# Hybrid layer: bidirectional gated recurrence plus dilated windowed attention, then feed-forward

A Trainium2 kernel in Tile, and a series of changes to it. Each change is traced through the code, then its result is given.

The kernel runs one layer over 512 tokens, with most dense products split into high and low float32r parts and formed by three matmuls in `mm3`. A Python `Driver` interleaves generator chains for the recurrence, the attention units and the gates with the dense matmuls, and its `Slots` counters pace the use of the shared PSUM and SBUF tiles. Attention group 0 works on token-ordered columns; `by_class` then rewrites `hh` and `hl` so that column 128r + 32b + a holds token 16a + 4b + r, which groups 1 and 2 use for their dilated windows. `combine` sends the softmax statistics of groups 1 and 2 through the DRAM tile `dst` back to token order and weighs the three groups. Waits derived from each tile's accesses, and the slots of each tag, order the engines and the DMAs.

## The inputs

The reference program's inputs, by name, type and shape:

~~~text
x: float32 [1, 512, 1024]
norm1_w: float32 [1, 1024]
w_in: float32 [1, 1024, 8736]
dn_conv_w: float32 [1, 3, 1536]
dn_a_log: float32 [1, 2, 8]
dn_dt_bias: float32 [1, 2, 8]
dn_out_norm_w: float32 [1, 64]
attn_q_norm_w: float32 [1, 64]
attn_k_norm_w: float32 [1, 64]
w_dn_out: float32 [1, 512, 1024]
w_attn_out: float32 [1, 512, 1024]
w_o: float32 [1, 1024, 1024]
norm2_w: float32 [1, 1024]
w_ffn_up: float32 [1, 1024, 5632]
ffn_conv_w: float32 [1, 3, 5632]
w_ffn_down: float32 [1, 2816, 1024]
~~~

## The kernel

This version passes the check below. Parts that the changes do not touch are left out, as marked.

~~~python
from contextlib import ExitStack
import numpy as np
import concourse.bass as bass
import concourse.bacc as bacc
import concourse.tile as tile
from concourse import mybir
from concourse.bass_utils import run_bass_kernel_spmd
F32 = mybir.dt.float32
F32R = mybir.dt.float32r
I32 = mybir.dt.int32
AF = mybir.ActivationFunctionType
ALU = mybir.AluOpType
AX = mybir.AxisListType
PSUM = bass.MemoryType.PSUM
DRAM = bass.MemoryType.DRAM
D = 1024
T = 512
KD = 8
EPS = 1e-6
NF = 22
BIG = -1e34
SLOPES = [float(np.float32(2.0) ** np.float32(-8.0 * (i + 1) / 24)) for i in range(24)]
V_N1, V_N2, V_CW, V_FCW = 0, 8, 16, 52
V_WQ, V_WK, V_ONW, V_DT, V_AL, V_END = 184, 185, 186, 187, 203, 219
C_ID, C_BO, C_CUM, C_QKM, C_END = 0, 128, 256, 512, 640
C_G0, C_G1, C_G2, C_AEND = 0, 768, 896, 928
UNITS = [(0, p) for p in range(4)] + [(g, p) for p in range(4) for g in (1, 2)]
GATES = [(n, d) for n in ("GA", "GB") for d in range(8)]
LAST = 5
SEQ = ([("K", 0), ("Q", 0), ("Q", 1), ("Q", 2), ("U", 0), ("Q", 3)] + [("V", i) for i in range(4)]
# ... lines 31 to 34 left out
LOAD, HOP, TRIP, LATE, SOON, EARLY = 4.5, 3.0, 8.0, 1.7, 0.9, 0.6
PACE = 1.0
TAIL, WARM = 2, 11
NBLK = {"K": 8, "Q": 2, "V": 2, "U": 8, "Z": 2, "YB": 1, "GB": 2, "GP": 4, "YA": 1, "GA": 2, "WO": 2}
WIDTH = {"U": 384, ("U", 0): 416}
class Stream:
    def __init__(self, drv, nc, pool, src, widths, ahead, bufs, tag, on_pool=()):
        self.drv, self.nc, self.pool, self.src, self.widths, self.ahead = drv, nc, pool, src, widths, ahead
        self.on_pool = on_pool
        self.bufs, self.tag = bufs, tag
        self.parts, self.loaded = [], []
        self.at = 0
    def load(self, upto):
        while len(self.loaded) < min(upto, len(self.widths)):
            b = len(self.loaded)
            w, wmax = self.widths[b], self.src.shape[2]
            st = self.pool.tile([128, wmax], F32, name="wst", tag="st" + self.tag, bufs=3)
            self.nc.sync.dma_start(st[:, :w], self.src[b, :, :w])
            self.loaded.append(st)
    def fetch(self, upto):
        nc = self.nc
        while len(self.parts) < min(upto, len(self.widths)):
# ... lines 57 to 61 left out
            hi = self.pool.tile([128, wmax], F32R, name="whi", tag="hi" + self.tag, bufs=self.bufs)
            lo = self.pool.tile([128, wmax], F32R, name="wlo", tag="lo" + self.tag, bufs=self.bufs)
            self.drv.S(w).activation(hi[:, :w], st[:, :w], AF.Copy)
            eng = self.drv.G if b in self.on_pool else self.drv.V
            eng(w).tensor_tensor(lo[:, :w], st[:, :w], hi[:, :w].bitcast(F32), ALU.subtract)
            self.parts.append((hi, lo))
    def block(self, ahead=None):
        self.fetch(self.at + 1 + (self.ahead if ahead is None else ahead))
        r = self.parts[self.at]
        self.parts[self.at] = None
        self.at += 1
        return r
class Tiles:
    def __init__(self, stream, per):
        self.s, self.per, self.i, self.cur = stream, per, 0, None
    def next(self):
        if self.i % self.per == 0:
            self.cur = self.s.block()
        j = (self.i % self.per) * 128
        self.i += 1
        return self.cur[0][:, j:j + 128], self.cur[1][:, j:j + 128]
class Slots:
    def __init__(self, n):
        self.t = [0.0] * n
    def ready(self, k, now):
        return len(self.t) >= k and sorted(self.t)[k - 1] <= now
    def take(self, k):
        self.t = sorted(self.t)[k:]
class Driver:
    def __init__(self, nc):
        self.nc = nc
        self.now, self.chains = 0.0, []
        self.ready = self.end = 0.0
        self.free = {"V": 0.0, "S": 0.0, "G": 0.0}
    def reset(self):
        self.now = self.ready = self.end = 0.0
        self.free = {"V": 0.0, "S": 0.0, "G": 0.0}
    def charge(self, e, us):
        t = max(self.free[e], self.ready) + us
        self.free[e] = t
        self.end = max(self.end, t)
    def V(self, n, k=1):
        self.charge("V", k * max(0.28, 0.08 + n * 1.2e-3))
        return self.nc.vector
    def S(self, n, k=1):
        self.charge("S", k * (0.2 + n * 0.83e-3))
        return self.nc.scalar
    def G(self, n):
        self.charge("G", 0.15 + n * 2.2e-3)
        return self.nc.gpsimd
    def pe(self, us):
        self.now += us
        self.ready = max(self.ready, self.now) + 0.2
        self.end = max(self.end, self.ready)
    def add(self, gen, delay=0.0):
        c = [gen, self.now + delay, True, None]
        self.chains.append(c)
        return c
    def step(self, c):
        self.ready = self.end = max(self.now, c[1])
        r = next(c[0], False)
        if r is False:
            c[2] = False
            self.chains.remove(c)
        else:
            end = max(self.end, self.now)
            late = LATE if r == "pe" else SOON if r == "soon" else None
            c[1], c[3] = (end + (r or 0.0), None) if late is None else (end + late, end + EARLY)
        self.ready = self.end = self.now
    def due(self, ahead=0.3):
        batch = False
        while True:
            d = [c for c in self.chains if c[1] <= self.now + ahead or batch and c[3] and c[3] <= self.now]
            if not d:
                return
            c = min(d, key=lambda c: c[1])
            batch = batch or c[3] is not None
            self.step(c)
    def dense(self, cost):
        self.now += cost
        self.ready = self.end = self.now
        self.due()
    def next(self):
        d = min(self.chains, key=lambda c: c[1])
        self.now = max(self.now, d[1])
        self.step(d)
    def until(self, done):
        while not done():
            self.next()
    def finish(self, c):
        self.until(lambda: not c[2])
    def room(self, slots, k=1, spare=0):
        while not slots.ready(k + spare, self.now + 0.3):
            yield 0.3
        slots.take(k)
    def need(self, slots, k=1):
        while not slots.ready(k, self.now + 0.3):
            if len(slots.t) >= k:
                self.now = max(self.now, min(sorted(slots.t)[k - 1], min([c[1] for c in self.chains], default=1e9)))
                self.due(0.0)
            else:
                self.next()
        slots.take(k)
    def give(self, slots, k=1):
        slots.t += [self.end] * k
def hybrid(tc, A, out):
    nc = tc.nc
    ctx = ExitStack()
    def pool(stack, name, side=None, **kw):
        kw.setdefault("reuse_waits", "tile")
        if side:
            kw["side"] = side
        return stack.enter_context(tc.tile_pool(name=name, bufs=1, **kw))
# ... lines 175 to 179 left out
    pd = ctx.enter_context(tc.tile_pool(name="pd", bufs=4, space=PSUM))
    pg = ctx.enter_context(tc.tile_pool(name="pg", bufs=4, space=PSUM))
    dr = ctx.enter_context(tc.tile_pool(name="dr", bufs=1, space=DRAM))
    wp = pool(ctx, "wp")
    n1ctx = ExitStack()
    def dense_ps():
        return pd.tile([128, 512], F32, name="dps", tag="d")
    def small_ps():
        return pg.tile([128, 512], F32, name="gps", tag="g")
    T2, PG, PD = Slots(6), Slots(4), Slots(4)
    def t2(name):
        return tp.tile([128, T], F32, name=name, tag="t2", bufs=6)
    def split(hi, lo, x):
        S(512).activation(hi, x, AF.Copy)
        V(512).tensor_tensor(lo, x, hi.bitcast(F32), ALU.subtract)
    def newton(y, x, tmp, scale, bias):
        n = x.shape[-1]
        V(n).tensor_scalar(x, x, scale, bias, op0=ALU.mult, op1=ALU.add)
        V(n).tensor_scalar(y.bitcast(I32), x.bitcast(I32), -0.5, float(0x5f3759df), op0=ALU.mult, op1=ALU.add)
        for _ in range(3):
            V(n).tensor_mul(tmp, x, y)
            V(n).scalar_tensor_tensor(tmp, tmp, -0.5, y, op0=ALU.mult, op1=ALU.mult)
            V(n).scalar_tensor_tensor(y, tmp, 1.5, y, op0=ALU.add, op1=ALU.mult)
    vec = cp.tile([128, V_END], F32, name="vec")
    con = cp.tile([128, C_END], F32, name="con")
    ident = con[:, C_ID:C_ID + 128]
    nc.sync.dma_start(vec, A["vec"])
    ones = cp.tile([128, 128], F32, name="ones")
    nc.gpsimd.memset(ones, 1.0)
    ws = Stream(drv, nc, wp, A["wa"], [WIDTH.get(x, WIDTH.get(x[0], 512)) for x in SEQ for _ in range(NBLK[x[0]])], 3, 5, "a",
                {b for b, n in enumerate(n for n, _ in SEQ for _ in range(NBLK[n])) if n in ("U", "Q", "V", "Z", "GA", "GB", "GP")})
    wt = Tiles(ws, 4)
    hh, hl = [None] * KD, [None] * KD
    flags = {}
    def parts(k, n):
        hh[k] = cp.tile([128, T], F32R, name="h" + n, tag=f"hh{k}")
        hl[k] = cp.tile([128, T], F32R, name="l" + n, tag=f"hl{k}")
    def hidden(k, xk):
        parts(k, "h")
        w = vec[:, V_N1 + k:V_N1 + k + 1]
        nc.scalar.activation(hh[k], xk, AF.Copy, scale=w)
        nc.vector.scalar_tensor_tensor(hl[k], xk, w, hh[k].bitcast(F32), op0=ALU.mult, op1=ALU.subtract)
    tokens = lambda x: x.rearrange("p (a b r) -> p r b a", b=4, r=4)
    classes_of = lambda x: x.rearrange("p (r b a) -> p r b a", r=4, b=4)
    used = []
    def by_classes():
        xr = []
        for k in range(KD):
            while len(xr) < min(k + 2, KD):
                yield from drv.room(T2)
                xr.append(t2("xk"))
                nc.sync.dma_start(xr[-1], A["xt"][:, len(xr) - 1, :])
            while k not in used:
                yield 0.3
            drv.add(by_class(k, xr[k]), -2.0)
    def by_class(k, xk):
        w = vec[:, V_N1 + k:V_N1 + k + 1]
        V(512).scalar_tensor_tensor(xk, xk, w, rstd_[0], op0=ALU.mult, op1=ALU.mult)
        yield -2.0
        parts(k, "r")
        xo = tokens(xk)
        ho, lo = (classes_of(a) for a in (hh[k], hl[k]))
        S(1024).activation(ho, xo, AF.Copy)
        yield -2.0
        V(900).tensor_tensor(lo, xo, ho.bitcast(F32), ALU.subtract)
        drv.give(T2)
        flags["class", k] = True
        if k == 2:
            flags["rewrite"] = True
        if k == KD - 1:
            del flags["rewrite"]
    acc = cp.tile([128, T], F32, name="acc", tag="rstd")
    def mm3(ps, wh, wl, xh, xl, first, last):
        nc.tensor.matmul(ps, wh, xh, start=first, stop=False)
        nc.tensor.matmul(ps, wh, xl, start=False, stop=False)
        nc.tensor.matmul(ps, wl, xh, start=False, stop=last)
    kps = [dense_ps() for _ in range(4)]
    warm = small_ps()
    for _ in range(WARM):
        nc.tensor.matmul(warm[:, 0:128], ones, ones, start=True, stop=True)
    xs = []
    def load_x(upto):
        while len(xs) < min(upto, KD):
            xs.append(t2("xk"))
            nc.sync.dma_start(xs[-1], A["xt"][:, len(xs) - 1, :])
    load_x(1)
    ws.load(1)
    load_x(2)
    for k in range(KD):
        xk = xs[k]
        ws.fetch(min(k + 2, 8))
        load_x(k + 3)
        hidden(k, xk)
        sq = acc if k == 0 else t2("sq")
        nc.scalar.activation(sq, xk, AF.Square)
        if k:
            nc.gpsimd.tensor_tensor(acc, acc, sq, ALU.add)
        if k == 5:
            nc.sync.dma_start(con, A["con"])
        if k == KD - 1:
            ws.fetch(9)
        wh, wl = ws.block(0)
        for m in range(4):
            c = slice(m * 128, m * 128 + 128)
            mm3(kps[m], wh[:, c], wl[:, c], hh[k], hl[k], k == 0, k == KD - 1)
    drv.reset()
    drv.need(PD, 4)
    rtok = cp.tile([128, 2, 4], F32, name="rtok")
    rtmp = cp.tile([128, 2, 4], F32, name="rtmp")
    rstd_ = []
    def rownorm():
# ... lines 291 to 304 left out
        rstd_.append(cp.tile([128, T], F32, name="rstd", tag="rstd"))
# ... lines 306 to 308 left out
    wqk = cp.tile([128, 1], F32, name="wqk")
    nc.vector.scalar_tensor_tensor(wqk, vec[:, V_WQ:V_WQ + 1], 0.125, vec[:, V_WK:V_WK + 1],
                                   op0=ALU.mult, op1=ALU.mult)
    onwh = cp.tile([128, 1], F32, name="onwh")
# ... lines 313 to 316 left out
    kq = nb.tile([128, 4, 4, 2, 2, 64], F32, name="kq", tag="a")
    cx = nb.tile([128, 2, 4, 8, 64], F32, name="cx", tag="b")
    kt = nb.tile([128, 4, 512], F32, name="kt", tag="c")
    sm = n1.tile([128, 13, 64], F32, name="sm")
    egd = n1.tile([128, 2, 4, 2, 4], F32, name="egd")
    na = n1.tile([128, 2, 8], F32, name="na")
    def cm_dense(rhs_h, rhs_l, n, ps=None):
        if ps is None:
            drv.need(PD)
            ps = dense_ps()
        for k in range(n):
            wh, wl = wt.next()
            mm3(ps, wh, wl, rhs_h(k), rhs_l(k), k == 0, k == n - 1)
            drv.dense(0.695)
        return ps
    def h_dense(ps=None):
        return cm_dense(lambda k: hh[k], lambda k: hl[k], KD, ps)
    def pair_dense():
        drv.need(PD, 2)
        ps = [dense_ps(), dense_ps()]
        for k0 in (0, 4):
            for i in range(2):
                wh, wl = ws.block()
                for k in range(k0, k0 + 4):
                    drv.until(lambda: ("class", k) in flags)
                    c = slice((k - k0) * 128, (k - k0) * 128 + 128)
                    mm3(ps[i], wh[:, c], wl[:, c], hh[k], hl[k], k == 0, k == KD - 1)
                    drv.dense(0.695)
        return ps
    def conv(src, w0, scale_bc):
        w = [vec[:, w0 + i:w0 + i + 1] for i in range(3)]
        pre = t2("pre")
        V(512).tensor_tensor(pre, src, scale_bc, ALU.mult)
        yield pre
        y = t2("cy")
        S(512).activation(y, pre, AF.Copy, scale=w[1])
        yield y
        V(512).scalar_tensor_tensor(y[:, 1:], pre[:, :-1], w[0], y[:, 1:], op0=ALU.mult, op1=ALU.add)
        V(512).scalar_tensor_tensor(y[:, :-1], pre[:, 1:], w[2], y[:, :-1], op0=ALU.mult, op1=ALU.add)
        yield y
    def begin(gen):
        c = drv.add(gen)
        drv.step(c)
    done = {"Q": 0, "K": 0, "V": 0}
    def qkv_tile(n, m, dst, ps, slots):
        while not rstd_:
            yield 0.3
# ... lines 364 to 382 left out
    DIAG = ((0, 0), (1, 1), (0, 1), (1, 0))
    HALF = [slice(0, 64), slice(64, 128)]
# ... lines 385 to 392 left out
    pre0 = n1.tile([128, 2048], F32, name="pre0", tag="tmp")
    ab = pre0[:, 0:128].rearrange("p (s c) -> p s c", s=4)
    def decays():
# ... lines 396 to 401 left out
        for f in range(2):
            for hf in range(2):
                d = f ^ hf
                P = HALF[hf]
# ... lines 406 to 458 left out
        for hf in range(2):
            yield
            nc.sync.dma_start(dgd[:, :, hf].rearrange("f s (h t) -> (f s) h t", h=8), gT[:, hf * 64:hf * 64 + 64])
    def sumsq(ps, dst):
        yield from drv.room(T2)
        sq = t2("sq")
        S(512).activation(sq, ps, AF.Square)
        yield
        V(512).tensor_reduce(dst, h8(sq), axis=AX.X, op=ALU.add)
        drv.give(T2)
    ssk = sm[:, SSK].rearrange("p (a s h) -> p a s h", a=2, s=4)
    rq, rk, xk_ = sm[:, RK, 0:32], sm[:, RK, 32:64], sm[:, SSK, 32:64]
    def transposes(src):
        ps = small_ps()
        for p in range(4):
            nc.tensor.transpose(ps[:, p * 128:p * 128 + 128], src(p).rearrange("p f t -> p (f t)"), ident)
        pe(0.6)
        return ps
# ... lines 477 to 489 left out
    def q_norms():
# ... lines 491 to 512 left out
        for i, own in ((PRE, 0), (POST, 1)):
            G(64).memset(sm[:, i], 1.0)
            for f in range(2):
                P = HALF[f ^ own]
# ... lines 517 to 521 left out
    qd = rp.tile([128, 2, 4, 8, 64], F32, name="qd", tag="a")
    vt = rp.tile([128, 4, 512], F32, name="vt")
    actx = ExitStack()
    ap_ = pool(actx, "att", "right")
    acon = ap_.tile([128, C_AEND], F32, name="acon")
    dgd = dr.tile([2, 4, 2, T], F32, name="dgd")
    daw = dr.tile([4, 24, 128], F32, name="daw")
    dob = dr.tile([4, 128, T], F32, name="dob")
    dog = dr.tile([4, 128, T], F32, name="dog")
    dst = dr.tile([4, 2, T, 4], F32, name="dst")
    ogs, stats, obs_, spilled = {}, {}, [], []
    def att_dense(g, p, before):
# ... lines 534 to 538 left out
        def mm(i, k):
            wh, wl = parts[k]
            c = slice(i * 128, i * 128 + 128)
            mm3(pss[i][:, :width], hh[k][:, c], hl[k][:, c], wh[:, 0:width], wl[:, 0:width], k == 0, k == KD - 1)
            drv.dense(0.53)
# ... lines 544 to 555 left out
        for i in range(4):
            for k in range(KD - TAIL, KD):
                mm(i, k)
            if i == 0:
                before()
                qk = ap_.tile([128, 4, 256], F32, name="qk", tag="qk", bufs=1)
                v = ap_.tile([128, 5, 128], F32, name="v", tag="v", bufs=2)
# ... lines 563 to 569 left out
            else:
                r = rtok[:, 0, i:i + 1]
                S(256).activation(qk[:, i], ps[:, 0:256], AF.Copy, scale=r)
                S(128).activation(v[0:64, i + 1, :], ps[64:128, 256:384], AF.Copy, scale=r[64:128])
                S(128).activation(v[64:128, i, :], ps[0:64, 256:384], AF.Copy, scale=r[0:64])
            if first:
                for h in range(2):
                    f, n = (1, 7 - 2 * i - h) if i > 1 else (0, 2 * i + h)
                    S(32).activation(ab[HALF[f], n], ps[HALF[h], 384:416], AF.Copy, scale=r[HALF[h]])
            drv.give(PD)
        if first:
            flags["ab"] = True
        used.extend((KD - 2, KD - 1))
        return qk, v
    def att_norms(u, qk):
        g, p = UNITS[u]
        if g == 0:
            stats[p] = ap_.tile([128, 3, 4, 2, 2], F32, name="stat", tag="stat", bufs=4)
        yield from drv.room(T2, 2)
        ss = ap_.tile([128, 3, 16], F32, name="ass", tag="ass", bufs=2)
# ... lines 590 to 593 left out
        for i in range(2):
            V(512).tensor_reduce(ss[:, 0, i * 8:i * 8 + 8], sqs[i].rearrange("p i (a c) -> p i a c", c=64),
                                 axis=AX.X, op=ALU.add)
        drv.give(T2, 2)
        yield
# ... lines 599 to 601 left out
        V(1024).tensor_tensor(qk4, qk4, ss[:, 1].rearrange("p (i a) -> p i a", a=4)[:, :, :, None]
                              .to_broadcast([128, 4, 4, 64]), ALU.mult)
        yield "pe"
        while u and not flags.get(("scores", u - 1)):
            yield 0.5
        pad = 64 if g == 0 else 0
        yield from drv.room(PG, 2)
        qT = ap_.tile([128, 2, T], F32R, name="qT", tag="qT", bufs=1)
        kT = ap_.tile([128, 2, T + 128], F32R, name="kT", tag="kT", bufs=1)
        pq, pk = small_ps(), small_ps()
        for i in range(4):
            nc.tensor.transpose(pq[:, i * 128:(i + 1) * 128], qk[:, i, 0:128], ident)
        for i in range(4):
            nc.tensor.transpose(pk[:, i * 128:(i + 1) * 128], qk[:, i, 128:256], ident)
        pe(1.0)
        kh, kl = kT[:, 0, pad:pad + T], kT[:, 1, pad:pad + T]
        if g == 0:
            G(64).memset(kT[:, :, 0:64].bitcast(F32), 0.0)
            G(64).memset(kT[:, :, 576:640].bitcast(F32), 0.0)
        if g == 2:
            S(512).activation(qT[:, 0].bitcast(F32), pq, AF.Copy)
            V(512).tensor_scalar(kh.bitcast(F32), pk, wqk, None, op0=ALU.mult)
        else:
            S(512).activation(qT[:, 0], pq, AF.Copy)
            S(512).activation(kh, pk, AF.Copy, scale=wqk)
            yield -0.4
            V(512).tensor_tensor(qT[:, 1], pq, qT[:, 0].bitcast(F32), ALU.subtract)
            V(512).scalar_tensor_tensor(kl, pk, wqk, kh.bitcast(F32), op0=ALU.mult, op1=ALU.subtract)
        drv.give(PG, 2)
        flags["qk", u] = qT, kT
        yield
        flags["split", u] = True
    def att_softmax(u, v):
        g, p = UNITS[u]
        stat = stats[p]
        while not flags.get(("split", u)):
            yield 0.3
        qT, kT = flags["qk", u]
        w = 256 if g == 0 else 128
        nt = 512 // w
        sbs, pts = {}, {}
        def scores(b):
            if b == 0:
                yield "pe"
            yield from drv.room(PG, 2)
            pss = [small_ps().rearrange("p (t c) -> p t c", t=nt) for _ in range(2)]
            for t in range(nt):
                i = (b + t) * 128
                for n, (x, y) in enumerate(((0, 0), (0, 1), (1, 0))):
                    for h in range(2):
                        H = slice(h * 64, h * 64 + 64)
                        nc.tensor.matmul(pss[h][:, t], qT[H, x, i:i + 128], kT[H, y, i:i + w],
                                         start=(n == 0), stop=(n == 2))
            if g == 0:
                rel = acon[:, C_G0 + b * 128:C_G0 + b * 128 + 512].rearrange("p (t c) -> p t c", t=2)
            else:
                rel = acon[:, None, C_G1:C_G1 + 128].to_broadcast([128, 4, 128])
            pe(1.5)
            for h in range(2):
                sb = sbs[b, h] = ap_.tile([128, nt, w], F32, name="sb", tag="sb", bufs=3)
                V(512).scalar_tensor_tensor(sb, rel, SLOPES[g * 8 + 2 * p + h], pss[h], op0=ALU.mult, op1=ALU.add)
                drv.give(PG)
                V(512).tensor_reduce(stat[:, g, b:b + nt, h, 0], sb, axis=AX.X, op=ALU.max, negate=True)
                if h == 0:
                    drv.add(exps(b, 0), drv.end - drv.now)
            if b or nt == 4:
                flags["scores", u] = True
            yield
            yield from exps(b, 1)
        def exps(b, h):
            for t in range(nt):
                st = stat[:, g, b + t, h]
                S(w, 1.15).activation(sbs[b, h][:, t], sbs[b, h][:, t], AF.Exp, bias=st[:, 0:1], accum_out=st[:, 1:2])
            yield
            flags["exp", u, b, h] = True
        def turns(b):
            while ("exp", u, b, 0) not in flags or ("exp", u, b, 1) not in flags:
                yield 0.3
            yield "pe"
            yield from drv.room(PG, 2)
            for h in range(2):
                pv = small_ps()
                pt = pts[b, h] = ap_.tile([128, nt, w], F32, name="pt", tag="pt", bufs=2)
                sbf, ptf = sbs[b, h].rearrange("p t c -> p (t c)"), pt.rearrange("p t c -> p (t c)")
                for c in range(0, 512, 128):
                    nc.tensor.transpose(pv[:, c:c + 128], sbf[:, c:c + 128], ident)
                pe(0.5)
                if h:
                    S(512).activation(ptf, pv, AF.Copy)
                else:
                    V(512).tensor_copy(ptf, pv)
                drv.give(PG)
        def values(b):
            yield from drv.room(PG)
            po = small_ps()
            for t in range(nt):
                for c in range(w // 128):
                    for h in range(2):
                        H = slice(h * 64, h * 64 + 64)
                        nc.tensor.matmul(po[H, t * 128:t * 128 + 128], v[:, b + t + c, H],
                                         pts[b, h][:, t, c * 128:c * 128 + 128], start=(c == 0), stop=(c == w // 128 - 1))
            pe(0.8)
            if g == 0:
                S(256).activation(o[:, b * 128:b * 128 + 256], po[:, 0:256], AF.Copy)
            else:
                S(512).activation(tokens(o), classes_of(po), AF.Copy)
            drv.give(PG)
        def blocks():
            yield "pe"
            yield from drv.room(PG, 2)
            ps = [small_ps()[:, 0:128].rearrange("p (t c) -> p t c", t=4) for _ in range(2)]
            B = [slice(b * 32, b * 32 + 32) for b in range(4)]
            q, k = (a[:, 0].bitcast(F32) for a in (qT, kT))
            for t in range(4):
                for b in range(4):
                    for h in range(2):
                        H, c = HALF[h], slice(t * 128 + b * 32, t * 128 + b * 32 + 32)
                        nc.tensor.matmul(ps[h][B[b], t], q[H, c], k[H, c], start=True, stop=True)
            pe(1.6)
            sb = ap_.tile([128, 2, 4, 32], F32, name="sb", tag="sb", bufs=3)
            sf = sb.rearrange("p h t c -> p (h t) c")
            pt = []
            for h in range(2):
                pt.append(ap_.tile([128, 4, 128], F32, name="pt", tag="pt", bufs=2))
                G(512).memset(pt[h], 0.0)
            rel = acon[:, None, C_G2:C_G2 + 32].to_broadcast([128, 4, 32])
            for h in range(2):
                V(128).scalar_tensor_tensor(sb[:, h], rel, SLOPES[16 + 2 * p + h], ps[h], op0=ALU.mult, op1=ALU.add)
            drv.give(PG, 2)
            flags["scores", u] = True
            m = stat[:, 2, :, :, 0].rearrange("p t h -> p h t")
            V(256).tensor_reduce(m, sb, axis=AX.X, op=ALU.max, negate=True)
            V(256).tensor_tensor(sb, sb, m[:, :, :, None].to_broadcast([128, 2, 4, 32]), ALU.add)
            yield
            S(256).activation(sf, sf, AF.Exp)
            yield
            V(256).tensor_reduce(stat[:, 2, :, :, 1].rearrange("p t h -> p h t"), sb, axis=AX.X, op=ALU.add)
            for b in range(4):
                for h in range(2):
                    V(128).transpose(pt[h][B[b], :, B[b]], sb[B[b], h])
            yield "pe"
            yield from drv.room(PG)
            po = small_ps()
            for t in range(4):
                for h in range(2):
                    nc.tensor.matmul(po[HALF[h], t * 128:t * 128 + 128], v[:, t, HALF[h]], pt[h][:, t], start=True, stop=True)
            pe(1.2)
            S(512).activation(tokens(o), classes_of(po), AF.Copy)
            drv.give(PG)
            flags["done", u] = True
            yield
        while g == 1 and p and combs[p - 1][2]:
            yield 0.5
        if g == 2:
            o = ogs[g, p] = ap_.tile([128, T], F32, name="og", tag="og", bufs=3)
            yield from blocks()
            return
        yield from scores(0)
        o = ogs[g, p] = ap_.tile([128, T], F32, name="og", tag="og", bufs=3)
        yield from turns(0)
        if g == 0:
            due = drv.end + LATE
            yield from scores(2)
            yield max(0.0, due - drv.now)
            yield from values(0)
            yield
            yield from turns(2)
        yield "pe"
        yield from values(0 if g else 2)
        flags["done", u] = True
        yield
        if g == 0:
            nc.sync.dma_start(dog[p], o)
    def combine(p):
        stat = stats[p]
        yield
        nstat = ap_.tile([128, 3, 4, 2, 2], F32, name="nstat")
        for g in (1, 2):
            for b in range(4):
                nc.sync.dma_start(dst[p, g - 1].rearrange("(a b r) c -> b a (r c)", b=4, r=4)[b],
                                  stat[b * 32:b * 32 + 32, g].rearrange("p r h c -> p (r h c)"))
        yield HOP
        for g in (1, 2):
            nc.sync.dma_start(nstat[:, g].rearrange("p a h c -> p a (h c)"),
                              dst[p, g - 1].rearrange("(a p) c -> p a c", p=128))
        V(16).tensor_copy(nstat[:, 0], stat[:, 0])
        yield HOP
        al = ap_.tile([128, 3, 4, 2], F32, name="al")
        nM = ap_.tile([128, 4, 2], F32, name="nM")
        tt = ap_.tile([128, 4, 2], F32, name="tt")
        V(16).tensor_tensor(nM, nstat[:, 0, :, :, 0], nstat[:, 1, :, :, 0], ALU.min)
        V(16).tensor_tensor(nM, nM, nstat[:, 2, :, :, 0], ALU.min)
        for g in range(3):
            V(16).tensor_tensor(al[:, g], nM, nstat[:, g, :, :, 0], ALU.subtract)
        yield
        S(24).activation(al, al, AF.Exp)
        yield
        for g in range(3):
# ... lines 800 to 803 left out
        aw = ap_.tile([128, 3, 2, 4], F32, name="aw")
        V(16).tensor_tensor(aw, al.rearrange("p g a h -> p g h a"),
                                tt.rearrange("p a h -> p h a")[:, None].to_broadcast([128, 3, 2, 4]), ALU.mult)
        yield "pe"
        yield from drv.room(PG)
        yield from drv.room(T2)
        ps = small_ps()
        nc.tensor.transpose(ps[0:24, 0:128], aw.rearrange("p g h a -> p (g h a)"), ident)
        pe(0.3)
# ... lines 813 to 815 left out
        yield
        nc.sync.dma_start(daw[p], awT)
        o = ogs[0, p] = ap_.tile([128, T], F32, name="og", tag="og", bufs=3)
        nc.sync.dma_start(o, dog[p])
        yield HOP
        drv.give(T2)
        es = []
        for g in range(3):
            while len(es) < min(g + 2, 3):
                yield from drv.room(T2)
                e = t2("alb")
                for h in range(2):
                    c = (len(es) * 2 + h) * 4
                    nc.sync.dma_start(e[HALF[h]], daw[p, c:c + 4].rearrange("a t -> (a t)")[None].to_broadcast([64, T]))
                es.append((e, drv.now + LOAD))
            yield max(0.0, es[g][1] - drv.now)
# ... lines 832 to 844 left out
    vT = nv.tile([128, 4, 4, 2, 64], F32, name="vT")
    def v_tokens():
        for s in range(4):
            yield from drv.room(PG)
            ps = transposes(lambda p: vT[:, p, s])
            V(512).tensor_tensor(h8(vt[:, s]), h8(ps), bc64(sm[:, NRM, s * 8:s * 8 + 8]), ALU.mult)
            drv.give(PG)
            yield 0.5
        vctx.close()
    def gram(s):
        yield from drv.room(PG, 2)
        pg_ = [small_ps(), small_ps()]
        for p in range(4):
            for e, hf in DIAG:
                R = HALF[e]
# ... lines 860 to 873 left out
    def masks(f, s):
        G(512).tensor_tensor(cx[:, f, s], cx[:, f, s], bc64(hs(AA, f, s)), ALU.mult)
        c = C_QKM + f * 64
        G(512).tensor_tensor(qd[:, f, s], qd[:, f, s], con[:, None, c:c + 64].to_broadcast([128, 8, 64]), ALU.mult)
        yield
    dgs = {}
    def gram_pre(s):
        for f in range(2):
            dg = dgs[s, f] = nv.tile([128, T], F32, name="dg", tag="dg", bufs=2)
            for hf in range(2):
                nc.sync.dma_start(dg[HALF[hf]], dgd[f, s, hf][None].to_broadcast([64, T]))
        yield LOAD
        for f in range(2):
            dg = dgs[s, f]
            V(512).tensor_tensor(h8(dg), h8(dg), bc64(hs(GS, f, s)), ALU.subtract)
            V(512).scalar_tensor_tensor(dg, dg, -1.0, dg, op0=ALU.mult, op1=ALU.min)
            yield
            S(512).activation(dg, dg, AF.Exp)
    def chain():
# ... lines 893 to 911 left out
        dl = dr.tile([128, 2, 32, 32], F32, name="dl")
        dx = dr.tile([2, 128, 2, 32, 32], F32, name="dx")
        lt = n3.tile([128, 2, 32, 32], F32, name="lt", tag="lt")
        xi = n3.tile([128, 2, 32, 32], F32, name="xi", tag="xi")
        tmp = n1.tile([128, 2048], F32, name="tmp", tag="tmp")
# ... lines 917 to 919 left out
        for f in range(2):
            for a in range(2):
                for b in range(2):
                    P = slice(a * 64 + b * 32, a * 64 + b * 32 + 32)
# ... lines 924 to 938 left out
        xt_ = n3.tile([128, 2, 32, 32], F32, name="xt_", tag="lt")
# ... lines 940 to 944 left out
        aux = n1.tile([128, 2, 32, 32], F32, name="aux", tag="tmp")
        cxf = cx.rearrange("p f s h t -> p f (s h) t")
        for f in range(2):
            for a in range(2):
                fwd = f == a
                for b in range(2):
                    P = slice(a * 64 + b * 32, a * 64 + b * 32 + 32)
# ... lines 952 to 954 left out
                P = slice(a * 64 + b * 32, a * 64 + b * 32 + 32)
# ... lines 956 to 960 left out
        qt = n3.tile([128, 2, 32, 32], F32, name="qt", tag="xi")
# ... lines 962 to 984 left out
        for f, blk in enumerate(blks):
            for n0 in (0, 16):
# ... lines 987 to 996 left out
                for i, (P0, P1, fwd) in enumerate(blk):
                    PO = P0 if fwd else P1
# ... lines 999 to 1008 left out
        oo = n1.tile([128, 4, 512], F32, name="oo", tag="tmp")
# ... lines 1010 to 1013 left out
        for st in range(8):
            f, s = (0, st) if st < 4 else (1, 7 - st)
            hv = [HALF[f], HALF[1 - f]]
            vs = n5.tile([128, 512], F32, name="vs", tag="vs", bufs=2)
            G(512).tensor_tensor(h8(vs), h8(vt[:, s]), bc64(hs(PRE, f, s)), ALU.mult)
            r = vs
            if st:
# ... lines 1021 to 1027 left out
                r = n5.tile([128, 512], F32, name="r", tag="r", bufs=1)
# ... lines 1029 to 1037 left out
            for h in range(8):
                for d in range(2):
                    P = hv[d]
# ... lines 1041 to 1043 left out
            if st < 7:
                w2 = n5.tile([128, 512], F32, name="w2", tag="w2", bufs=1)
                V(512).tensor_tensor(h8(w2), h8(pw), bc64(hs(PO2, f, s)), ALU.mult)
                w1 = n5.tile([128, 512], F32, name="w1", tag="w1", bufs=1)
# ... lines 1048 to 1057 left out
                Sn = n5.tile([128, 2, 4, 64], F32, name="S", tag="S", bufs=2)
# ... lines 1059 to 1068 left out
            else:
                w1 = n5.tile([128, 512], F32, name="w1", tag="w1", bufs=1)
# ... lines 1071 to 1077 left out
            for h in range(8):
                for d in range(2):
                    P = hv[d]
                    nc.tensor.matmul(po[P, h * 64:h * 64 + 64], qd[P, f, s, h], w1[P, h * 64:h * 64 + 64],
                                     start=True, stop=True)
            if st:
# ... lines 1084 to 1089 left out
                t3 = n5.tile([128, 512], F32, name="t3", tag="t3", bufs=1)
# ... lines 1091 to 1112 left out
    def norms():
        for u in range(12):
            while u not in soft:
                yield 0.3
            yield from att_norms(u, soft[u][0])
    def queue():
        for u in range(12):
            while u not in soft:
                yield 0.3
            yield from att_softmax(u, soft[u][1])
            g, p = UNITS[u]
            if g == 2:
                combs[p] = drv.add(combine(p))
    drv.add(norms())
    att = drv.add(queue())
    def att_unit(u):
        def before():
            drv.until(lambda: (u == 0 or ("qk", u - 1) in flags) and (u < 2 or ("done", u - 2) in flags))
        soft[u] = att_dense(*UNITS[u], before)
    dsz = dr.tile([4, 128, T], F32, name="dsz")
    dgt = dr.tile([16, 128, T], F32, name="dgt")
    def out_gate(p, ps):
# ... lines 1135 to 1139 left out
        th = t2("zth")
        S(512).activation(th, z, AF.Tanh, scale=0.5)
        S(512).activation(z, z, AF.Copy, scale=onwh)
        yield
        V(512).scalar_tensor_tensor(z, th, 1.0, z, op0=ALU.add, op1=ALU.mult)
# ... lines 1145 to 1147 left out
    def gate(i, ps, classes):
        yield from drv.room(T2)
        t = t2("gt")
        if classes:
            S(1024).activation(tokens(t), classes_of(ps), AF.Tanh, scale=0.5)
            drv.give(PD)
        else:
            V(512).tensor_tensor(t, ps, rstd_[0], ALU.mult)
            drv.give(PD)
            yield
            S(512).activation(t, t, AF.Tanh, scale=0.5)
        S(0).dma_start(dgt[i], t)
        drv.give(T2)
    order = SEQ[1:SEQ.index(("YA", 0))]
    classes = False
    def dense(n, i):
        if n == "U":
            att_unit(i)
        elif n == "Q" and i < 3:
            drv.need(PG)
            begin(qkv_tile("Q", i, kq[:, i, :, 1], h_dense(small_ps()), PG))
            if i == 1:
                nc.sync.dma_start(acon, A["acon"])
        elif n == "Q":
            begin(qkv_tile("Q", i, kq[:, i, :, 1], h_dense(), PD))
# ... lines 1173 to 1189 left out
    ob2 = nb.tile([128, 2, 4, T], F32R, name="ob2", tag="a")
    oa2 = nb.tile([128, 2, 4, T], F32R, name="oa2", tag="b")
    sz = nb.tile([128, 4, 512], F32, name="sz", tag="c")
    ga = rp.tile([128, 8, T], F32, name="ga", tag="a")
    obh, obl, oah, oal = ob2[:, 0], ob2[:, 1], oa2[:, 0], oa2[:, 1]
    obs_ += [obh, obl]
    for p in range(4):
        nc.sync.dma_start(sz[:, p], dsz[p])
    def reload():
        for p in spilled:
            yield from drv.room(T2)
            x = t2("xo")
            nc.sync.dma_start(x, dob[p])
            yield LOAD
            split(obh[:, p], obl[:, p], x)
            drv.give(T2)
# ... lines 1206 to 1208 left out
    def post():
        fo = n1.tile([128, 5, 32], F32, name="fo")
# ... lines 1211 to 1256 left out
    mh = mp.tile([128, KD, T], F32R, name="mh")
    ml = mp.tile([128, KD, T], F32R, name="ml")
    gb = []
    def load_gb(upto):
        while len(gb) < min(upto, KD):
            gb.append(t2("gb"))
            nc.sync.dma_start(gb[-1], dgt[KD + len(gb) - 1])
# ... lines 1264 to 1275 left out
    x1 = xp.tile([128, KD, T], F32, name="x1")
    h2h = [cp.tile([128, T], F32R, name="h2h", tag=f"hh{k}") for k in range(KD)]
    h2l = [cp.tile([128, T], F32R, name="h2l", tag=f"hl{k}") for k in range(KD)]
    xs.clear()
    acc2 = xp.tile([128, T], F32, name="acc2")
# ... lines 1281 to 1301 left out
    def norm2():
# ... lines 1303 to 1311 left out
        rstd2 = cp.tile([128, T], F32, name="rstd2", tag="rstd")
        nc.vector.tensor_copy(rstd2, ps)
        rs_.append(rstd2)
    def up():
        return cm_dense(lambda k: h2h[k], lambda k: h2l[k], KD)
    def conved(ps, w0, scale_bc):
        y = None
        for t in conv(ps, w0, scale_bc):
            if y is None:
                drv.give(PD)
            y = t
        return y
# ... lines 1324 to 1327 left out
    ah = f2.tile([128, 11, T], F32R, name="ah")
    al_ = f2.tile([128, 11, T], F32R, name="al_")
    t2 = lambda name: f2.tile([128, T], F32, name=name, tag="f2", bufs=6)
# ... lines 1331 to 1345 left out
def prep(inputs):
# ... lines 1347 to 1352 left out
    def cm(w):
        k, m = w.shape[0] // 128, w.shape[1] // 128
        return w.reshape(k, 128, m, 128).transpose(2, 0, 1, 3)
    def rows(t):
        return list(t.reshape(-1, 4, 128, 128).transpose(0, 2, 1, 3).reshape(-1, 128, 512))
    src = {"Q": cm(wqkv[:, :512]), "V": cm(wqkv[:, 1024:]), "Z": cm(wz), "GB": cm(wgb), "GA": cm(wga),
           "YB": cm(f("w_attn_out")[0]), "YA": cm(f("w_dn_out")[0]), "WO": cm(f("w_o")[0])}
    blocks = []
    for n, i in SEQ:
        if n == "K":
            new = list(kp(wqkv[:, 512:1024]))
        elif n == "U":
            g, p = UNITS[i]
            c = slice((g * 8 + 2 * p) * 64, (g * 8 + 2 * p + 2) * 64)
            new = list(np.concatenate([kp(wq)[:, :, c], kp(wk)[:, :, c], kp(wv)[:, :, c]]
                                      + ([kp(wa_), kp(wb_)] if i == 0 else []), axis=2))
        elif n == "GP":
            a, b = (rows(src[m][j]) for m, j in GATES[i:i + 2])
# ... lines 1371 to 1373 left out
        assert len(new) == NBLK[n]
        blocks += new
    wa = np.zeros((len(blocks), 128, 512), np.float32)
    for i, b in enumerate(blocks):
        wa[i, :, :b.shape[1]] = b
    up = f("w_ffn_up")[0]
# ... lines 1380 to 1388 left out
    def phase(v):
        r = np.stack([v, v[::-1]])
        return np.repeat(r.transpose(1, 0, 2).reshape(2, 16), 64, axis=0)
    vec = np.concatenate([col(f("norm1_w")[0]), col(f("norm2_w")[0]), pc(f("dn_conv_w")[0]), fc,
                          two(f("attn_q_norm_w")[0]), two(f("attn_k_norm_w")[0]), two(f("dn_out_norm_w")[0]),
                          phase(f("dn_dt_bias")[0]), phase(f("dn_a_log")[0])], axis=1)
    assert vec.shape[1] == V_END
    i = np.arange(128)[:, None]
    j = np.arange(128)[None, :]
    jj = np.arange(256)[None, :] - 64
    rel = np.abs(i - jj)
    base = np.where(rel <= 64, -rel, BIG)
    g0 = [np.where(jj >= 0, base, BIG), base, np.where(jj < 128, base, BIG)]
    rel = np.abs(i - j)
    rel = np.abs(4 * (i % 32 - j % 32) + i // 32 - j // 32)
    g1 = np.where(rel <= 64, -4.0 * rel, BIG)
    g2 = -16.0 * np.abs(i % 32 - np.arange(32)[None, :])
    same = i // 64 == j // 64
    pre, suf = same & (i <= j), same & (i >= j)
    low = j < 64
    cum0 = np.where(low, pre, suf)
    cum1 = np.where(low, suf, pre)
    f64 = np.arange(64)[None, :]
    fm, bm = f64 >= i % 64, f64 <= i % 64
    m0 = np.where(i < 64, fm, bm)
    m1 = np.where(i < 64, bm, fm)
    con = np.concatenate([np.eye(128), same, cum0, cum1, m0, m1], axis=1)
    acon = np.concatenate(g0 + [g1, g2], axis=1)
    assert con.shape[1] == C_END and acon.shape[1] == C_AEND
    xt = x.T.reshape(8, 128, T).transpose(1, 0, 2)
    r = {"xt": xt, "vec": vec, "con": con, "acon": acon, "wa": wa, "wb": wb}
    return {k: np.ascontiguousarray(v.astype(np.float32)) for k, v in r.items()}
def kernel(**inputs):
    arrays = prep(inputs)
    nc = bacc.Bacc("TRN2", target_bir_lowering=False, num_devices=1)
    A = {n: nc.dram_tensor("in_" + n, a.shape, F32, kind="ExternalInput").ap() for n, a in arrays.items()}
    out = nc.dram_tensor("out_0_dram", (128, KD, T), F32, kind="ExternalOutput").ap()
    with tile.TileContext(nc) as tc:
        hybrid(tc, A, out)
    r = run_bass_kernel_spmd(nc, [{"in_" + n: a for n, a in arrays.items()}], core_ids=[0])
    o = r.results[0]["out_0_dram"]
    return np.ascontiguousarray(o.transpose(2, 1, 0)).reshape(1, T, D)
~~~

## The check

Each version is built for the chip and then run in the instruction-level simulator with its race detector on. The run must end, and the outputs must be finite and agree with the reference within bounds. A version can fail by a data race (a PSUM bank conflict among them), a semaphore race, a deadlock, NaN or inf, wrong values, a read of memory that it has not written, or a refusal by the build. The simulator fills memory that was never written with NaN and refuses most reads of bytes that still belong to an earlier tile. Tile gives a tile its slot at its first write; tiles of one tag take their slots in the order in which the code first writes them, while other ready work may be reordered; a deadlock over slots is found when the kernel is built.

## Change 1, to the kernel above

This one passes the check and is taken as given; a later change starts from it.

~~~diff
--- before.py
+++ after.py
@@ -655,7 +655,8 @@
             if g == 0:
                 rel = acon[:, C_G0 + b * 128:C_G0 + b * 128 + 512].rearrange("p (t c) -> p t c", t=2)
             else:
-                rel = acon[:, None, C_G1:C_G1 + 128].to_broadcast([128, 4, 128])
+                c0 = C_G1 if g == 1 else C_G2
+                rel = acon[:, None, c0:c0 + 128].to_broadcast([128, 4, 128])
             pe(1.5)
             for h in range(2):
                 sb = sbs[b, h] = ap_.tile([128, nt, w], F32, name="sb", tag="sb", bufs=3)
~~~

## Change 2, to the kernel above

~~~diff
--- before.py
+++ after.py
@@ -708,26 +708,22 @@
             drv.give(PG)
         def blocks():
             yield "pe"
-            yield from drv.room(PG, 2)
-            ps = [small_ps()[:, 0:128].rearrange("p (t c) -> p t c", t=4) for _ in range(2)]
+            yield from drv.room(PG)
+            ps = small_ps()[:, 0:256].rearrange("p (h t c) -> p h t c", h=2, t=4)
             B = [slice(b * 32, b * 32 + 32) for b in range(4)]
             q, k = (a[:, 0].bitcast(F32) for a in (qT, kT))
             for t in range(4):
                 for b in range(4):
                     for h in range(2):
                         H, c = HALF[h], slice(t * 128 + b * 32, t * 128 + b * 32 + 32)
-                        nc.tensor.matmul(ps[h][B[b], t], q[H, c], k[H, c], start=True, stop=True)
+                        nc.tensor.matmul(ps[B[b], h, t], q[H, c], k[H, c], start=True, stop=True)
             pe(1.6)
             sb = ap_.tile([128, 2, 4, 32], F32, name="sb", tag="sb", bufs=3)
             sf = sb.rearrange("p h t c -> p (h t) c")
-            pt = []
-            for h in range(2):
-                pt.append(ap_.tile([128, 4, 128], F32, name="pt", tag="pt", bufs=2))
-                G(512).memset(pt[h], 0.0)
             rel = acon[:, None, C_G2:C_G2 + 32].to_broadcast([128, 4, 32])
             for h in range(2):
-                V(128).scalar_tensor_tensor(sb[:, h], rel, SLOPES[16 + 2 * p + h], ps[h], op0=ALU.mult, op1=ALU.add)
-            drv.give(PG, 2)
+                V(128).scalar_tensor_tensor(sb[:, h], rel, SLOPES[16 + 2 * p + h], ps[:, h], op0=ALU.mult, op1=ALU.add)
+            drv.give(PG)
             flags["scores", u] = True
             m = stat[:, 2, :, :, 0].rearrange("p t h -> p h t")
             V(256).tensor_reduce(m, sb, axis=AX.X, op=ALU.max, negate=True)
@@ -736,15 +732,16 @@
             S(256).activation(sf, sf, AF.Exp)
             yield
             V(256).tensor_reduce(stat[:, 2, :, :, 1].rearrange("p t h -> p h t"), sb, axis=AX.X, op=ALU.add)
-            for b in range(4):
-                for h in range(2):
-                    V(128).transpose(pt[h][B[b], :, B[b]], sb[B[b], h])
+            pt = ap_.tile([128, 2, 4, 32], F32, name="pt", tag="pt", bufs=2)
+            V(256).transpose(pt.rearrange("p h t c -> p (h t c)"), sb.rearrange("p h t c -> p (h t c)"))
             yield "pe"
             yield from drv.room(PG)
             po = small_ps()
             for t in range(4):
-                for h in range(2):
-                    nc.tensor.matmul(po[HALF[h], t * 128:t * 128 + 128], v[:, t, HALF[h]], pt[h][:, t], start=True, stop=True)
+                for b in range(4):
+                    for h in range(2):
+                        nc.tensor.matmul(po[HALF[h], t * 128 + b * 32:t * 128 + b * 32 + 32], v[B[b], t, HALF[h]],
+                                         pt[B[b], h, t], start=True, stop=True)
             pe(1.2)
             S(512).activation(tokens(o), classes_of(po), AF.Copy)
             drv.give(PG)
~~~

In blocks, both heads' scores now share one PSUM tile, one transpose writes a compact pt in place of the zero-filled pair, and the value matmuls contract 32 partitions each. Two things are to be checked: whether matmuls reading different partition ranges can write the same bank of ps and po, and whether pt[B[b], h, t] holds the transposed block that v[B[b], t, HALF[h]] must multiply.

`small_ps()` is one [128, 512] F32 tile, 2 KiB per partition, which is one PSUM bank. `ps` puts head 0 in its columns 0-127 and head 1 in columns 128-255. At t = 0 and b = 0 two neighbouring matmuls read `q[H, c]` on partitions 0-63 and on 64-127, and both write `ps[B[b], h, t]` on partitions 0-31. Their columns are disjoint, and no data dependency puts a wait between them. The Trainium skill ("PSUM — Partial Sum Buffer") says that different row tiles may not access one bank at the same time. Matmuls of different row tiles of one tiling mode, as these two are, overlap, starting about 4 ns apart, so the two writes collide.

`po` repeats this: the four 32-row ranges of `v[B[b], t, HALF[h]]` write the same partitions of one bank. Those matmuls need `pt`, which is made from `ps`, so `ps` is met first.

The transpose turns each 32x32 block of `sb`, queries by keys, into keys by queries on the same partitions. `v[B[b], t, HALF[h]]` holds those keys, so `pt` matches; the unordered bank writes remain.

Verdict: it fails with a data race.

Result: the version failed with a data race.

~~~text
PsumBankConflict: PSUM bank conflict (core 0): PE WRITE(gps_3337) and the earlier PE WRITE(gps_3337) both use PSUM bank 7, partitions 0-31, and nothing orders them: the earlier instruction is PE instruction #1571 and engine PE is only synchronized with PE instructions through #1555. PSUM collision: two Tensor Engine matmuls from different row tiles (stationary operands at SBUF partitions 0 and 64, tiling mode 64x32) write the same PSUM bank quadrant (partitions 0-31 and 0-31) without ordering. The PE array runs different row tiles of one tiling mode concurrently; on trn2 this is NRT error 1004 (PSUM_COLLISION) at 4 or more fp32 columns per matmul and silently wrong sums at 1-2 columns. Order the two with a semaphore wait, or put them on different banks. (neuron-cc's scheduler fences such pairs, in a pass concourse does not run; Tile serializes the accesses to each PSUM bank.)
[cut]
~~~

## Change 3, to the kernel above

~~~diff
--- before.py
+++ after.py
@@ -1149,7 +1149,8 @@
         yield from drv.room(T2)
         t = t2("gt")
         if classes:
-            S(1024).activation(tokens(t), classes_of(ps), AF.Tanh, scale=0.5)
+            S(1024).activation(t.rearrange("p (j r) -> p r j", r=4), ps.rearrange("p (r j) -> p r j", r=4), AF.Tanh,
+                               scale=0.5)
             drv.give(PD)
         else:
             V(512).tensor_tensor(t, ps, rstd_[0], ALU.mult)
~~~

In gate, the classes branch now scatters ps into t through a two-level (r j) and (j r) pair of views instead of classes_of and tokens. Two things are to be checked: whether the column order of ps, as by_class wrote it into hh and hl, is the order the new view assumes, and whether the two views together write every column of t before the DMA to dgt.

`by_class` copies `tokens(xk)` into `classes_of(hh[k])`, so class column 128r + 32b + a holds token 16a + 4b + r. `pair_dense` holds each k until `("class", k) in flags` and streams `hh[k]` and `hl[k]` as the moving operand, so its `ps` has those columns. The new views read column 128r + j and write column 4j + r of `t`. With j = 32b + a, the value goes to column 128b + 4a + r. That equals 16a + 4b + r only where 31b = 3a. With a below 32 and b below 4, this leaves (a, b) = (0, 0) and (31, 3), which is 8 of 512 columns. Column 1, for one, belongs to token 16 and lands in column 4.

With r from 0 to 3 and j from 0 to 127, each view names all 512 columns once. One activation therefore writes all of `t` before `S(0).dma_start(dgt[i], t)` reads it, and nothing unwritten is stored. The gate stored in `dgt[i]` is finite, but 504 of its columns carry another token's value.

Verdict: it gives wrong values.

Result: the version gave wrong values.

~~~text
output 0 (1, 512, 1024): relative error 3.996e-01 (under 2e-2 is asked for); farthest at (0, 215, 519): -0.714573085308075 for -4.319425106048584
~~~

## Change 4, to the kernel above

~~~diff
--- before.py
+++ after.py
@@ -237,8 +237,8 @@
         V(512).scalar_tensor_tensor(xk, xk, w, rstd_[0], op0=ALU.mult, op1=ALU.mult)
         yield -2.0
         parts(k, "r")
-        xo = tokens(xk)
-        ho, lo = (classes_of(a) for a in (hh[k], hl[k]))
+        xo = xk.rearrange("p (j r) -> p r j", r=4)
+        ho, lo = (a.rearrange("p (r j) -> p r j", r=4) for a in (hh[k], hl[k]))
         S(1024).activation(ho, xo, AF.Copy)
         yield -2.0
         V(900).tensor_tensor(lo, xo, ho.bitcast(F32), ALU.subtract)
~~~

In by_class, the columns of hh and hl are now ordered by residue r and then by j, in place of the order that classes_of gives. Two things are to be checked: whether the masks in acon and the 32-wide blocks of blocks match the new column order, and whether values, blocks, gate and combine return results to token order from that same order.

The new views put token 4j + r in column 128r + j, so position j of class r stands for token 4j + r. `g1` still uses `np.abs(4 * (i % 32 - j % 32) + i // 32 - j // 32)`, which counts steps of 4 tokens between positions 32b + a that hold tokens 16a + 4b + r. For positions 0 and 96 it gives 3, and the pair is admitted. They now hold tokens r and 384 + r, 96 steps apart, beyond the limit of 64. Positions 0 and 1 are charged 4 steps for a distance of 1. `blocks` charges 16 tokens per position inside each `B[b]`, but neighbours there are now 4 tokens apart.

On the way back, `values`, `blocks` and `gate` still pair `tokens(...)` with `classes_of(...)`, so position 1 of class 0, which holds token 4, is written to column 16. `combine` sends partition 1, with the statistics of tokens 4-7, to rows 16-19 of `dst`. Every map still covers all 512 columns, so the output is finite, but groups 1 and 2 score wrong pairs and deliver to wrong tokens.

Verdict: it gives wrong values.

Result: the version gave wrong values.

~~~text
output 0 (1, 512, 1024): relative error 5.792e-01 (under 2e-2 is asked for); farthest at (0, 216, 3): 3.886631488800049 for -1.242121696472168
~~~

## Change 5, on top of change 1

~~~diff
--- before.py
+++ after.py
@@ -23,7 +23,7 @@
 V_N1, V_N2, V_CW, V_FCW = 0, 8, 16, 52
 V_WQ, V_WK, V_ONW, V_DT, V_AL, V_END = 184, 185, 186, 187, 203, 219
 C_ID, C_BO, C_CUM, C_QKM, C_END = 0, 128, 256, 512, 640
-C_G0, C_G1, C_G2, C_AEND = 0, 768, 896, 928
+C_G0, C_G1, C_G2, C_AEND = 0, 768, 896, 1024
 UNITS = [(0, p) for p in range(4)] + [(g, p) for p in range(4) for g in (1, 2)]
 GATES = [(n, d) for n in ("GA", "GB") for d in range(8)]
 LAST = 5
@@ -237,8 +237,8 @@
         V(512).scalar_tensor_tensor(xk, xk, w, rstd_[0], op0=ALU.mult, op1=ALU.mult)
         yield -2.0
         parts(k, "r")
-        xo = tokens(xk)
-        ho, lo = (classes_of(a) for a in (hh[k], hl[k]))
+        xo = xk.rearrange("p (j r) -> p r j", r=4)
+        ho, lo = (a.rearrange("p (r j) -> p r j", r=4) for a in (hh[k], hl[k]))
         S(1024).activation(ho, xo, AF.Copy)
         yield -2.0
         V(900).tensor_tensor(lo, xo, ho.bitcast(F32), ALU.subtract)
@@ -618,15 +618,11 @@
         if g == 0:
             G(64).memset(kT[:, :, 0:64].bitcast(F32), 0.0)
             G(64).memset(kT[:, :, 576:640].bitcast(F32), 0.0)
-        if g == 2:
-            S(512).activation(qT[:, 0].bitcast(F32), pq, AF.Copy)
-            V(512).tensor_scalar(kh.bitcast(F32), pk, wqk, None, op0=ALU.mult)
-        else:
-            S(512).activation(qT[:, 0], pq, AF.Copy)
-            S(512).activation(kh, pk, AF.Copy, scale=wqk)
-            yield -0.4
-            V(512).tensor_tensor(qT[:, 1], pq, qT[:, 0].bitcast(F32), ALU.subtract)
-            V(512).scalar_tensor_tensor(kl, pk, wqk, kh.bitcast(F32), op0=ALU.mult, op1=ALU.subtract)
+        S(512).activation(qT[:, 0], pq, AF.Copy)
+        S(512).activation(kh, pk, AF.Copy, scale=wqk)
+        yield -0.4
+        V(512).tensor_tensor(qT[:, 1], pq, qT[:, 0].bitcast(F32), ALU.subtract)
+        V(512).scalar_tensor_tensor(kl, pk, wqk, kh.bitcast(F32), op0=ALU.mult, op1=ALU.subtract)
         drv.give(PG, 2)
         flags["qk", u] = qT, kT
         yield
@@ -705,59 +701,11 @@
             if g == 0:
                 S(256).activation(o[:, b * 128:b * 128 + 256], po[:, 0:256], AF.Copy)
             else:
-                S(512).activation(tokens(o), classes_of(po), AF.Copy)
+                S(512).activation(o.rearrange("p (j r) -> p r j", r=4), po.rearrange("p (r j) -> p r j", r=4), AF.Copy)
             drv.give(PG)
-        def blocks():
-            yield "pe"
-            yield from drv.room(PG, 2)
-            ps = [small_ps()[:, 0:128].rearrange("p (t c) -> p t c", t=4) for _ in range(2)]
-            B = [slice(b * 32, b * 32 + 32) for b in range(4)]
-            q, k = (a[:, 0].bitcast(F32) for a in (qT, kT))
-            for t in range(4):
-                for b in range(4):
-                    for h in range(2):
-                        H, c = HALF[h], slice(t * 128 + b * 32, t * 128 + b * 32 + 32)
-                        nc.tensor.matmul(ps[h][B[b], t], q[H, c], k[H, c], start=True, stop=True)
-            pe(1.6)
-            sb = ap_.tile([128, 2, 4, 32], F32, name="sb", tag="sb", bufs=3)
-            sf = sb.rearrange("p h t c -> p (h t) c")
-            pt = []
-            for h in range(2):
-                pt.append(ap_.tile([128, 4, 128], F32, name="pt", tag="pt", bufs=2))
-                G(512).memset(pt[h], 0.0)
-            rel = acon[:, None, C_G2:C_G2 + 32].to_broadcast([128, 4, 32])
-            for h in range(2):
-                V(128).scalar_tensor_tensor(sb[:, h], rel, SLOPES[16 + 2 * p + h], ps[h], op0=ALU.mult, op1=ALU.add)
-            drv.give(PG, 2)
-            flags["scores", u] = True
-            m = stat[:, 2, :, :, 0].rearrange("p t h -> p h t")
-            V(256).tensor_reduce(m, sb, axis=AX.X, op=ALU.max, negate=True)
-            V(256).tensor_tensor(sb, sb, m[:, :, :, None].to_broadcast([128, 2, 4, 32]), ALU.add)
-            yield
-            S(256).activation(sf, sf, AF.Exp)
-            yield
-            V(256).tensor_reduce(stat[:, 2, :, :, 1].rearrange("p t h -> p h t"), sb, axis=AX.X, op=ALU.add)
-            for b in range(4):
-                for h in range(2):
-                    V(128).transpose(pt[h][B[b], :, B[b]], sb[B[b], h])
-            yield "pe"
-            yield from drv.room(PG)
-            po = small_ps()
-            for t in range(4):
-                for h in range(2):
-                    nc.tensor.matmul(po[HALF[h], t * 128:t * 128 + 128], v[:, t, HALF[h]], pt[h][:, t], start=True, stop=True)
-            pe(1.2)
-            S(512).activation(tokens(o), classes_of(po), AF.Copy)
-            drv.give(PG)
-            flags["done", u] = True
-            yield
+        yield from scores(0)
         while g == 1 and p and combs[p - 1][2]:
             yield 0.5
-        if g == 2:
-            o = ogs[g, p] = ap_.tile([128, T], F32, name="og", tag="og", bufs=3)
-            yield from blocks()
-            return
-        yield from scores(0)
         o = ogs[g, p] = ap_.tile([128, T], F32, name="og", tag="og", bufs=3)
         yield from turns(0)
         if g == 0:
@@ -778,9 +726,8 @@
         yield
         nstat = ap_.tile([128, 3, 4, 2, 2], F32, name="nstat")
         for g in (1, 2):
-            for b in range(4):
-                nc.sync.dma_start(dst[p, g - 1].rearrange("(a b r) c -> b a (r c)", b=4, r=4)[b],
-                                  stat[b * 32:b * 32 + 32, g].rearrange("p r h c -> p (r h c)"))
+            nc.sync.dma_start(dst[p, g - 1].rearrange("(i r) c -> i (r c)", r=4),
+                              stat[:, g].rearrange("p r h c -> p (r h c)"))
         yield HOP
         for g in (1, 2):
             nc.sync.dma_start(nstat[:, g].rearrange("p a h c -> p a (h c)"),
@@ -1150,7 +1097,8 @@
         yield from drv.room(T2)
         t = t2("gt")
         if classes:
-            S(1024).activation(tokens(t), classes_of(ps), AF.Tanh, scale=0.5)
+            S(1024).activation(t.rearrange("p (j r) -> p r j", r=4), ps.rearrange("p (r j) -> p r j", r=4), AF.Tanh,
+                               scale=0.5)
             drv.give(PD)
         else:
             V(512).tensor_tensor(t, ps, rstd_[0], ALU.mult)
@@ -1401,9 +1349,8 @@
     base = np.where(rel <= 64, -rel, BIG)
     g0 = [np.where(jj >= 0, base, BIG), base, np.where(jj < 128, base, BIG)]
     rel = np.abs(i - j)
-    rel = np.abs(4 * (i % 32 - j % 32) + i // 32 - j // 32)
     g1 = np.where(rel <= 64, -4.0 * rel, BIG)
-    g2 = -16.0 * np.abs(i % 32 - np.arange(32)[None, :])
+    g2 = np.where((i - j) % 4 == 0, -4.0 * rel, BIG)
     same = i // 64 == j // 64
     pre, suf = same & (i <= j), same & (i >= j)
     low = j < 64
~~~

The class order becomes (r j) throughout, group 2 goes through scores with a 128-column mask instead of blocks, and scores(0) moves ahead of the wait on combs. Two things are to be checked: whether by_class, the acon masks, values, gate and combine all agree on that order, and whether the tiles tagged sb, qT, kT and og still get slots without a cyclic wait.

`by_class` puts token 4j + r in column 128r + j. `g1` admits |i - j| <= 64, in steps of 4 tokens, at -4|i - j|. `g2` admits (i - j) % 4 == 0, which is a multiple of 16 tokens, at the same rate, and fills columns 896-1023 of 1024. `values` and `gate` send column 128r + j to 4j + r, and `combine` sends partition i, tile r, to row 4i + r. All five agree.

`qT` and `kT` have one slot each. `att_norms` writes them for unit u only after `("scores", u - 1)`, which `scores` sets behind the last matmul reading the previous pair; nt == 4 sets it for group 2 too. `sb` has three slots. A unit of group 1 or 2 takes two, and `queue` starts the next unit only after `turns(0)` has emitted their transposes. `scores(0)` gives back both PG slots before the wait on `combs`.

`o` is still taken after that wait, so the three `og` slots go to (1, p), (2, p) and combine's (0, p), and (1, p + 1) follows the end of `combine(p)`. Each slot wait points to readers emitted earlier, so no circle closes.

Verdict: it passes the check.

Result: the version passed the check.

## Change 6, to the kernel above

~~~diff
--- before.py
+++ after.py
@@ -777,9 +777,8 @@
         yield
         nstat = ap_.tile([128, 3, 4, 2, 2], F32, name="nstat")
         for g in (1, 2):
-            for b in range(4):
-                nc.sync.dma_start(dst[p, g - 1].rearrange("(a b r) c -> b a (r c)", b=4, r=4)[b],
-                                  stat[b * 32:b * 32 + 32, g].rearrange("p r h c -> p (r h c)"))
+            nc.sync.dma_start(dst[p, g - 1].rearrange("(i r) c -> i (r c)", r=4),
+                              stat[:, g].rearrange("p r h c -> p (r h c)"))
         yield HOP
         for g in (1, 2):
             nc.sync.dma_start(nstat[:, g].rearrange("p a h c -> p a (h c)"),
~~~

In combine, the four DMAs per group that write stat to dst through an (a b r) view become one DMA through an (i r) view. Two things are to be checked: whether the nstat loads still read dst only after all its rows are written, and whether partition i of stat holds the tokens 4i + r under the column order that by_class sets.

`dst` is a tile of the DRAM pool `dr`. One DMA per group now writes 128 partitions of 4 rows, which is all 512 rows of `dst[p, g - 1]`. The `nstat` loads come later in `combine` and read the same tile through `"(a p) c -> p a c"`. That read after write is tracked on the tile, so each load waits for the write's full completion count; `yield HOP` only puts off the chain's next step in the driver's model time. The first place holds.

`by_class` copies `tokens(xk)` into `classes_of(hh[k])`, so class column 128r + 32b + a holds token 16a + 4b + r. `scores` for group 1 and `blocks` for group 2 put the 128 columns of class r on the partitions of tile r, so partition i = 32b + a of `stat` carries tokens 16a + 4b + r. The new view writes partition i, tile r, to row 4i + r, which is 128b + 4a + r. Partition 1 holds tokens 16-19 and goes to rows 4-7; partition 32 holds tokens 4-7 and goes to rows 128-131. Only partitions 0 and 127 land in their own rows. The maxima that `al` takes from `nstat` for groups 1 and 2 are finite but nearly all belong to other tokens.

Verdict: it gives wrong values.

Result: the version gave wrong values.

~~~text
output 0 (1, 512, 1024): relative error 3.723e-01 (under 2e-2 is asked for); farthest at (0, 437, 795): -0.3287074565887451 for 2.9741830825805664
~~~
